# Hybrid network of feed-forward, two-branch attention, mLSTM and gated-recurrence layers

A Trainium2 kernel in Tile, and a series of changes to it. Each change is traced through the code, then its result is given.

The kernel keeps the 1024 by 512 activation as eight `act` tiles `h` in SBUF and passes them in turn through `ffn`, `mixer`, a second `ffn`, `mlstm`, `rglru` and a final norm. `wload` streams each weight block from HBM and divides it into a high and a low part, and `mm3` accumulates three matmuls per block into a PSUM bank. The vector and scalar engines evacuate the banks into SBUF tiles, most of them `act`, while the GpSimd engine does the powers, the masks and the diagonal scalings. Every buffer comes from a tagged pool with a fixed number of slots: 70 for `act`, eight for `bank`, four for each weight tag. Tile derives the waits between loads, engines and slot reuse from the reads and writes that it records.

## The inputs

The reference program's inputs, by name, type and shape:

~~~text
x: float32 [1, 512, 1024]
ffn1_norm: float32 [1, 1024]
ffn1_w_gate: float32 [1, 1024, 2816]
ffn1_w_up: float32 [1, 1024, 2816]
ffn1_w_down: float32 [1, 2816, 1024]
mix_norm: float32 [1, 1024]
w_in: float32 [1, 1024, 4352]
na_rpb: float32 [1, 8, 15, 31]
sink_logit: float32 [1, 8]
w_branch_a: float32 [1, 512, 1024]
w_branch_b: float32 [1, 512, 1024]
w_out: float32 [1, 1024, 1024]
ffn2_norm: float32 [1, 1024]
ffn2_w_gate: float32 [1, 1024, 2816]
ffn2_w_up: float32 [1, 1024, 2816]
ffn2_w_down: float32 [1, 2816, 1024]
final_norm: float32 [1024]
ln_g_2: float32 [2, 1024]
final_g_2: float32 [1024]
m_w_in_2: float32 [1, 1024, 6152]
m_conv_w_2: float32 [1, 4, 2048]
m_conv_b_2: float32 [1, 2048]
m_w_q_2: float32 [1, 4, 512, 256]
m_w_k_2: float32 [1, 4, 512, 256]
m_w_v_2: float32 [1, 4, 512, 512]
m_b_i_2: float32 [1, 4]
m_b_f_2: float32 [1, 4]
m_norm_w_2: float32 [1, 2048]
m_skip_2: float32 [1, 2048]
m_w_out_2: float32 [1, 2048, 1024]
r_w_in_2: float32 [1, 1024, 3072]
r_conv_w_2: float32 [1, 4, 1536]
r_conv_b_2: float32 [1, 1536]
r_w_a_2: float32 [1, 8, 192, 192]
r_b_a_2: float32 [1, 1536]
r_w_x_2: float32 [1, 8, 192, 192]
r_b_x_2: float32 [1, 1536]
r_lam_2: float32 [1, 1536]
r_w_out_2: float32 [1, 1536, 1024]
~~~

## The kernel

This version passes the check below.

~~~python
from contextlib import ExitStack
import concourse.bass as bass
import concourse.tile as tile
from concourse import mybir
from concourse.masks import make_identity
from concourse._compat import with_exitstack
F32 = mybir.dt.float32
F32R = mybir.dt.float32r
AF = mybir.ActivationFunctionType
ALU = mybir.AluOpType
PSUM = bass.MemoryType.PSUM
P = 128
T = 512
D = 1024
KD = D // P
FF = 2816
KF = FF // P
EPS = 1e-6
NEG = -1e30
BIG = 3e38
WU = 1024
VEC = {}
_n = 0
for _name, _w in (
    ("g1", 8), ("gm", 8), ("g2", 8), ("gf", 8), ("l0", 8), ("l1", 8), ("fin", 8),
    ("mcw", 64), ("mcb", 16), ("mnw", 16), ("msk", 16),
    ("rcw", 48), ("rcb", 12), ("rba", 12), ("rbx", 12), ("lam", 12),
    ("sink", 8), ("bi", 1), ("bf", 1),
):
    VEC[_name] = (_n, _w)
    _n += _w
NVEC = _n
@with_exitstack
def kernel_body(ctx: ExitStack, tc: tile.TileContext, a, out):
    nc = tc.nc
    V, S, G, PE = nc.vector, nc.scalar, nc.gpsimd, nc.tensor
    cp = ctx.enter_context(tc.tile_pool(name="cp", bufs=1))
    ap = ctx.enter_context(tc.tile_pool(name="ap", bufs=70))
    vp = ctx.enter_context(tc.tile_pool(name="vp", bufs=5))
    wp = ctx.enter_context(tc.tile_pool(name="wp", bufs=4))
    sp = ctx.enter_context(tc.tile_pool(name="sp", bufs=24))
    dp = ctx.enter_context(tc.tile_pool(name="dp", bufs=4))
    pp = ctx.enter_context(tc.tile_pool(name="pp", bufs=8, space=PSUM))
    def act_tile(dt=F32):
        return ap.tile([P, T], dt, tag="act", name="act")
    def bank():
        return pp.tile([P, T], F32, tag="bank", name="bank")
    def small(n):
        return sp.tile([P, 16], F32, tag="small", name="small")[:, :n]
    def f(t):
        return t.bitcast(F32)
    h = []
    for k in range(KD):
        t = act_tile()
        (S if k % 2 == 0 else G).dma_start(t, a["xT"][k * P : (k + 1) * P, :])
        h.append(t)
    vec = cp.tile([P, NVEC], F32, tag="vec", name="vec")
    G.dma_start(vec, a["vec"])
    def vc(name, i=0, n=None):
        o, w = VEC[name]
        return vec[:, o + i : o + i + (1 if n is None else n)]
    ident = cp.tile([P, P], F32, tag="ident", name="ident")
    make_identity(nc, ident)
    ones = cp.tile([P, T], F32, tag="ones", name="ones")
    V.memset(ones, 1.0)
    mhalf = cp.tile([P, 16], F32, tag="mhalf", name="mhalf")
    G.memset(mhalf, -0.5)
    def wload(src, cols=WU):
        raw = wp.tile([P, WU], F32, tag="raw", name="raw")
        nc.sync.dma_start(raw[:, :cols], src)
        hi = wp.tile([P, WU], F32R, tag="hi", name="hi")
        S.copy(hi[:, :cols], raw[:, :cols])
        lo = wp.tile([P, WU], F32R, tag="lo", name="lo")
        V.tensor_tensor(lo[:, :cols], raw[:, :cols], f(hi[:, :cols]), op=ALU.subtract)
        return hi, lo
    def mm3(ps, st, mv, start, stop):
        PE.matmul(ps, st[0], mv[0], start=start, stop=False)
        PE.matmul(ps, st[0], mv[1], start=False, stop=False)
        PE.matmul(ps, st[1], mv[0], start=False, stop=stop)
    def cut(pair, sl):
        return pair[0][:, sl], pair[1][:, sl]
    def split(x):
        hi = act_tile(F32R)
        S.copy(hi, x)
        lo = act_tile(F32R)
        V.tensor_tensor(lo, x, f(hi), op=ALU.subtract)
        return hi, lo
    def rowcol(t):
        return t.rearrange("p (r c) -> p r c", c=64)
    def colrow(t):
        return t.rearrange("p (c r) -> p r c", r=8)
    def operand(x, gain, perm=False):
        xs = []
        for k in range(KD):
            hi, lo = act_tile(F32R), act_tile(F32R)
            xi, hv, lv = (rowcol(x[k]), colrow(hi), colrow(lo)) if perm else (x[k], hi, lo)
            S.activation(hv, xi, AF.Copy, scale=gain[:, k : k + 1])
            V.scalar_tensor_tensor(lv, xi, gain[:, k : k + 1], f(hv), op0=ALU.mult, op1=ALU.subtract)
            xs.append((hi, lo))
        return xs
    def group(w, xs, ps=None, start=True, stop=True, base=0):
        if ps is None:
            ps = bank()
        n = len(xs)
        for k in range(n):
            c = (base + k) * P
            mm3(ps, cut(w, slice(c, c + P)), xs[k], start and k == 0, stop and k == n - 1)
        return ps
    def stats(x, perm=False):
        acc = None
        for k in range(KD):
            sq = act_tile()
            S.activation(sq, x[k], AF.Square)
            if k == KD - 1 and perm:
                t = act_tile()
                V.tensor_tensor(colrow(t), rowcol(sq), rowcol(acc), op=ALU.add)
                sq = t
            elif k:
                V.tensor_tensor(sq, sq, acc, op=ALU.add)
            acc = sq
        ps = bank()
        for b in range(4):
            PE.matmul(ps[:, b : b + 1], acc[:, b * P : (b + 1) * P], ones[:, :1], start=True, stop=True)
        ms = small(4)
        V.tensor_scalar(ms, ps[:, :4], 1.0 / D, EPS, op0=ALU.mult, op1=ALU.add)
        rs = small(4)
        G.tensor_tensor(rs, ms, mhalf[:, :4], op=ALU.pow)
        return rs, rows(rs)
    def rows(rs):
        ps = bank()
        for b in range(4):
            PE.matmul(ps[:, b * P : (b + 1) * P], rs[:, b : b + 1].to_broadcast([P, P]), ident, start=True, stop=True)
        rb = act_tile()
        V.tensor_copy(rb, ps)
        return rb
    def silu2(ps, rb):
        g = act_tile()
        V.tensor_tensor(g, ps, rb, op=ALU.mult)
        th = act_tile()
        S.activation(th, g, AF.Tanh, scale=0.5)
        s = act_tile()
        V.scalar_tensor_tensor(s, th, 1.0, g, op0=ALU.add, op1=ALU.mult)
        return s
    def ffn(x, gain, gu, dn):
        xs = operand(x, gain)
        _, rb = stats(x)
        pr = []
        for j in range(KF):
            pg = group(wload(gu[2 * j]), xs)
            pu = group(wload(gu[2 * j + 1]), xs)
            s = silu2(pg, rb)
            u = act_tile()
            V.tensor_tensor(u, pu, rb, op=ALU.mult)
            V.tensor_tensor(u, u, s, op=ALU.mult)
            pr.append(split(u))
        for o in range(KD):
            ps = bank()
            for k0 in range(0, KF, 8):
                k1 = min(KF, k0 + 8)
                w = wload(dn[o][:, k0 * P : k1 * P], (k1 - k0) * P)
                group(w, pr[k0:k1], ps, start=k0 == 0, stop=k1 == KF)
            V.scalar_tensor_tensor(x[o], ps, 0.25, x[o], op0=ALU.mult, op1=ALU.add)
    ffn(h, vc("g1", 0, 8), a["gu1"], a["dn1"])
    def mixer(x):
        xs = operand(x, vc("gm", 0, 8), perm=True)
        rs, rb = stats(x, perm=True)
        win = a["win"]
        qc, kc = [], []
        for i in range(4):
            ps = group(wload(win[i]), xs)
            t = act_tile()
            V.scalar_tensor_tensor(t, ps, 0.125, rb, op0=ALU.mult, op1=ALU.mult)
            qc.append(t)
        for i in range(4):
            ps = group(wload(win[4 + i]), xs)
            t = act_tile()
            V.tensor_tensor(t, ps, rb, op=ALU.mult)
            kc.append(t)
        vps = [bank() for _ in range(4)]
        for kk in range(4):
            w = wload(win[8 + kk])
            for b in range(4):
                for j in range(2):
                    k = 2 * kk + j
                    mm3(vps[b], cut(xs[k], slice(b * P, b * P + P)), cut(w, slice(j * T, (j + 1) * T)),
                        k == 0, k == KD - 1)
        va = []
        for b in range(4):
            t = act_tile()
            S.activation(t, vps[b], AF.Copy, scale=rs[:, b : b + 1])
            va.append(t)
        bias = []
        for i in range(6):
            t = act_tile()
            G.dma_start(t, a["bias"][i])
            bias.append(t)
        def softmax(ps, n, e, bt, nm, sm, i, init):
            sx = act_tile()
            V.tensor_tensor_reduce(sx[:, :n], ps, bt, scale=-1.0, scalar=init, op0=ALU.add, op1=ALU.min,
                                   accum_out=nm[:, i : i + 1])
            S.activation(e, sx[:, :n], AF.Exp, bias=nm[:, i : i + 1], scale=-1.0, accum_out=sm[:, i : i + 1])
        def diag(r):
            d = dp.tile([P, P], F32, tag="diag", name="diag")
            G.tensor_scalar(d, ident, r, None, op0=ALU.mult)
            return d
        ya = []
        for i in range(4):
            po = bank()
            for hf in range(2):
                for e in range(2):
                    ro = slice(64 * e, 64 * e + 64)
                    hd = slice((2 * i + e) * 64, (2 * i + e) * 64 + 64)
                    wid = (256, 256) if hf == 0 else (256, 128)
                    tot = sum(wid)
                    ps = bank()
                    for j in range(2):
                        b = 2 * hf + j
                        pj = ps[:, 256 * j : 256 * j + wid[j]]
                        if b < 3:
                            PE.matmul(pj, qc[i][ro, 64 + 128 * b : 192 + 128 * b], kc[i][ro, 128 * b : 128 * b + 256],
                                      start=True, stop=True)
                        else:
                            PE.matmul(pj[0:64], qc[i][ro, 0:64], kc[i][ro, 0:128], start=True, stop=True)
                            PE.matmul(pj[64:128], qc[i][ro, 448:512], kc[i][ro, 384:512], start=True, stop=True)
                    nm, sm, rc = small(2), small(2), small(2)
                    pm = act_tile()
                    for j in range(2):
                        if 2 * hf + j < 3:
                            bt = bias[i][:, e * 256 : e * 256 + 256]
                        else:
                            bt = bias[4 + i // 2][:, (2 * (i % 2) + e) * 128 : (2 * (i % 2) + e) * 128 + 128]
                        c = slice(256 * j, 256 * j + wid[j])
                        softmax(ps[:, c], wid[j], pm[:, c], bt, nm, sm, j, BIG)
                    V.reciprocal(rc, sm)
                    pt = bank()
                    dg = [diag(rc[:, j : j + 1]) for j in range(2)]
                    for c in range(0, tot, P):
                        PE.matmul(pt[:, c : c + P], pm[:, c : c + P], dg[c // 256], start=True, stop=True)
                    ptc = act_tile()
                    S.copy(ptc[:, :tot], pt[:, :tot])
                    for j in range(2):
                        b = 2 * hf + j
                        if b < 3:
                            for kb in range(2):
                                c = 256 * j + kb * P
                                PE.matmul(po[ro, 64 + 128 * b : 192 + 128 * b], va[b + kb][:, hd], ptc[:, c : c + P],
                                          start=kb == 0, stop=kb == 1)
                        else:
                            PE.matmul(po[ro, 0:64], va[0][:, hd], ptc[:, 256:320], start=True, stop=True)
                            PE.matmul(po[ro, 448:512], va[3][:, hd], ptc[:, 320:384], start=True, stop=True)
            ya.append(split(po))
        cos, sin = act_tile(), act_tile()
        G.dma_start(cos, a["rope"][0])
        G.dma_start(sin, a["rope"][1])
        def rope(ps, scale):
            t = act_tile()
            V.scalar_tensor_tensor(rowcol(t), colrow(ps), scale, colrow(rb), op0=ALU.mult, op1=ALU.mult)
            r = act_tile()
            for q in range(4):
                s = q ^ 1
                nc.sync.dma_start(r[32 * q : 32 * q + 32, :], t[32 * s : 32 * s + 32, :])
            V.tensor_tensor(r, r, sin, op=ALU.mult)
            V.tensor_tensor(t, t, cos, op=ALU.mult)
            V.tensor_tensor(t, t, r, op=ALU.add)
            return t
        kb_ = rope(group(wload(win[16]), xs), 1.0)
        qb = [rope(group(wload(win[12 + i]), xs), 0.125) for i in range(4)]
        ps = group(wload(win[17]), xs)
        t = act_tile()
        V.tensor_tensor(rowcol(t), colrow(ps), colrow(rb), op=ALU.mult)
        pv = bank()
        for b in range(4):
            PE.transpose(pv[:, b * P : (b + 1) * P], t[:, b * P : (b + 1) * P], ident)
        vb = act_tile()
        S.copy(vb, pv)
        def gate(i):
            ps = group(wload(win[i]), xs)
            g = act_tile()
            V.tensor_tensor(g, ps, rb, op=ALU.mult)
            S.activation(g, g, AF.Tanh, scale=0.5)
            return g
        ga = [gate(18 + o) for o in range(KD)]
        mask = act_tile()
        V.memset(mask[:, :384], 0.0)
        G.affine_select(mask[:, 0:128], mask[:, 0:128], pattern=[[1, 128]], compare_op=ALU.is_ge, fill=NEG,
                        base=0, channel_multiplier=-1)
        G.affine_select(mask[:, 256:384], mask[:, 256:384], pattern=[[-1, 128]], compare_op=ALU.is_ge, fill=NEG,
                        base=0, channel_multiplier=1)
        nsink = small(8)
        V.tensor_scalar(nsink, vc("sink", 0, 8), -1.0, None, op0=ALU.mult)
        yb = [(act_tile(F32R), act_tile(F32R)) for _ in range(4)]
        for nb in range(4):
            b0, b1 = max(0, nb - 1), min(4, nb + 2)
            n = (b1 - b0) * P
            mo = (b0 - nb + 1) * P
            po = bank()
            for g in range(2):
                ro = slice(64 * g, 64 * g + 64)
                nm, sm = small(4), small(4)
                es = []
                for i in range(4):
                    ps = bank()
                    PE.matmul(ps[:, :n], qb[i][ro, nb * P : nb * P + P], kb_[ro, b0 * P : b1 * P],
                              start=True, stop=True)
                    e = act_tile()
                    softmax(ps[:, :n], n, e[:, :n], mask[:, mo : mo + n], nm, sm, i,
                            nsink[:, 4 * g + i : 4 * g + i + 1])
                    es.append(e)
                rc = small(4)
                V.tensor_tensor(rc, nm, vc("sink", 4 * g, 4), op=ALU.add)
                S.activation(rc, rc, AF.Exp)
                V.tensor_tensor(rc, rc, sm, op=ALU.add)
                V.reciprocal(rc, rc)
                dg = [diag(rc[:, i : i + 1]) for i in range(4)]
                for kb in range(b0, b1):
                    pt = bank()
                    for i in range(4):
                        c = (kb - b0) * P
                        PE.matmul(pt[:, i * P : (i + 1) * P], es[i][:, c : c + P], dg[i], start=True, stop=True)
                    ptc = act_tile()
                    S.copy(ptc, pt)
                    PE.matmul(po[ro, :], vb[:, kb * P + 64 * g : kb * P + 64 * g + 64], ptc,
                              start=kb == b0, stop=kb == b1 - 1)
            for i in range(4):
                hv, lv = (colrow(z)[:, 2 * nb : 2 * nb + 2, :] for z in yb[i])
                pi = rowcol(po)[:, 2 * i : 2 * i + 2, :]
                S.copy(hv, pi)
                V.tensor_tensor(lv, pi, f(hv), op=ALU.subtract)
        gb = [gate(26 + o) for o in range(KD)]
        for br, gt, y in ((a["wba"], ga, ya), (a["wbb"], gb, yb)):
            for o2 in range(4):
                w = wload(br[o2])
                for j in range(2):
                    o = 2 * o2 + j
                    ps = group(w, y, base=4 * j)
                    V.scalar_tensor_tensor(gt[o], gt[o], 1.0, ps, op0=ALU.add, op1=ALU.mult)
        mg = []
        for o in range(KD):
            V.tensor_tensor(ga[o], ga[o], gb[o], op=ALU.add)
            mg.append(split(ga[o]))
        for o in range(KD):
            ps = group(wload(a["wout"][o]), mg)
            V.scalar_tensor_tensor(rowcol(x[o]), colrow(ps), 0.5, rowcol(x[o]), op0=ALU.mult, op1=ALU.add)
    mixer(h)
    ffn(h, vc("g2", 0, 8), a["gu2"], a["dn2"])
    def mlstm(x):
        g0 = small(8)
        V.tensor_tensor(g0, vc("gf", 0, 8), vc("l0", 0, 8), op=ALU.mult)
        xs = operand(x, g0)
        rs1, rb1 = stats(x)
        for k in range(KD):
            V.scalar_tensor_tensor(x[k], x[k], vc("gf", k), rb1, op0=ALU.mult, op1=ALU.mult)
        rs2, rb2 = stats(x)
        rs = small(4)
        V.tensor_tensor(rs, rs1, rs2, op=ALU.mult)
        rsh = small(4)
        V.tensor_scalar(rsh, rs, 0.5, None, op0=ALU.mult)
        rb = act_tile()
        V.tensor_tensor(rb, rb1, rb2, op=ALU.mult)
        nwh = small(16)
        V.tensor_scalar(nwh, vc("mnw", 0, 16), 0.5, None, op0=ALU.mult)
        skq = small(16)
        V.tensor_scalar(skq, vc("msk", 0, 16), 0.25, None, op0=ALU.mult)
        ps = group(wload(a["mif"]), xs)
        R = slice(0, 4)
        def row():
            return act_tile()[R, :]
        it, ft = row(), row()
        V.tensor_tensor(it, ps[0:4, :], rb[0:4, :], op=ALU.mult)
        V.tensor_scalar(it, it, vc("bi")[R], None, op0=ALU.add)
        V.tensor_tensor(ft, ps[32:36, :], rb[32:36, :], op=ALU.mult)
        V.tensor_scalar(ft, ft, vc("bf")[R], None, op0=ALU.add)
        t = row()
        V.scalar_tensor_tensor(t, ft, -1.0, ft, op0=ALU.mult, op1=ALU.max)
        S.activation(t, t, AF.Exp, scale=-1.0)
        l = log1p(t, row)
        V.scalar_tensor_tensor(ft, ft, 0.0, l, op0=ALU.min, op1=ALU.subtract)
        ct = row()
        V.tensor_tensor_scan(ct, ones[R, :], ft, 0.0, op0=ALU.mult, op1=ALU.add)
        gt = row()
        V.tensor_tensor(gt, it, ct, op=ALU.subtract)
        cm = row()
        V.tensor_tensor_scan(cm, ones[R, :], gt, 0.0, op0=ALU.mult, op1=ALU.max)
        mt = row()
        V.tensor_tensor(mt, ct, cm, op=ALU.add)
        ps = bank()
        for b in range(4):
            PE.transpose(ps[:, 4 * b : 4 * b + 4], gt[:, b * P : (b + 1) * P], ident[R, R])
            PE.transpose(ps[:, 16 + 4 * b : 20 + 4 * b], mt[:, b * P : (b + 1) * P], ident[R, R])
        gT = small(16)
        V.tensor_copy(gT, ps[:, 0:16])
        em = small(16)
        S.activation(em, ps[:, 16:32], AF.Exp, scale=-1.0)
        ys = []
        for hd in range(4):
            mh = a["mh"][hd]
            xm, xc2, xcs = [], [], []
            for j in range(4):
                ps = group(wload(mh[j]), xs)
                t = act_tile()
                V.tensor_tensor(t, ps, rb, op=ALU.mult)
                xm.append(split(t))
                c = conv(t, "mcw", 16, "mcb", 4 * hd + j)
                th = act_tile()
                S.activation(th, c, AF.Tanh, scale=0.5)
                V.scalar_tensor_tensor(c, th, 1.0, c, op0=ALU.add, op1=ALU.mult)
                xc2.append(c)
                xcs.append(split(c))
            vps = [bank() for _ in range(4)]
            for kk in range(2):
                w = wload(mh[14 + kk])
                for b in range(4):
                    for j in range(2):
                        k = 2 * kk + j
                        mm3(vps[b], cut(xm[k], slice(b * P, b * P + P)), cut(w, slice(j * T, (j + 1) * T)),
                            k == 0, k == 3)
            vt = []
            for b in range(4):
                t = vp.tile([P, T + 8], F32, tag="v", name="v")
                S.copy(t[:, :T], vps[b])
                G.memset(t[:, T : T + 1], 1.0)
                vt.append(t)
            qk = []
            for i in range(2):
                w = wload(mh[12 + i])
                w3 = tuple(z.rearrange("p (k m) -> p k m", k=4) for z in w)
                for m in range(2):
                    ps = bank()
                    for k in range(4):
                        mm3(ps, tuple(z[:, k, m * P : (m + 1) * P] for z in w3), xcs[k], k == 0, k == 3)
                    t = act_tile()
                    S.activation(t, ps, AF.Copy, scale=(1.0 / 32, 0.5)[i])
                    qk.append(t)
            z2 = []
            for j in range(4):
                z2.append(silu2(group(wload(mh[4 + j]), xs), rb))
            ops = [bank() for _ in range(4)]
            for kk in range(4):
                w = wload(mh[8 + kk])
                for b in range(4):
                    for j in range(2):
                        k = 2 * kk + j
                        mm3(ops[b], cut(xs[k], slice(b * P, b * P + P)), cut(w, slice(j * T, (j + 1) * T)),
                            k == 0, k == KD - 1)
            ot = []
            for b in range(4):
                t = act_tile()
                S.activation(t, ops[b], AF.Tanh, scale=rsh[:, b : b + 1])
                ot.append(t)
            ps = bank()
            PE.matmul(ps, ident[R, hd : hd + 1].to_broadcast([4, P]), cm, start=True, stop=True)
            cb = act_tile()
            V.tensor_copy(cb, ps)
            sm = []
            for s in range(4):
                n = T - s * P
                ps = bank()
                for k in range(2):
                    PE.matmul(ps[:, :n], qk[2 + k][:, s * P : s * P + P], qk[k][:, s * P :], start=k == 0, stop=k == 1)
                e = act_tile()
                V.tensor_scalar(e[:, :n], cb[:, s * P :], gT[:, 4 * s + hd : 4 * s + hd + 1], 0.0,
                                op0=ALU.subtract, op1=ALU.max)
                S.activation(e[:, :n], e[:, :n], AF.Exp, scale=-1.0)
                G.affine_select(e[:, :P], e[:, :P], pattern=[[1, P]], compare_op=ALU.is_ge, fill=0.0,
                                base=0, channel_multiplier=-1)
                V.tensor_tensor(e[:, :n], ps[:, :n], e[:, :n], op=ALU.mult)
                sm.append(e)
            s1, s2, dn, ss = small(4), small(4), small(4), small(4)
            qp = []
            for b in range(4):
                pa, pb = bank(), bank()
                for s in range(b + 1):
                    st = sm[s][:, (b - s) * P : (b - s) * P + P]
                    PE.matmul(pa[:, :256], st, vt[s][:, 0:256], start=s == 0, stop=s == b)
                    PE.matmul(pb[:, :257], st, vt[s][:, 256:513], start=s == 0, stop=s == b)
                V.tensor_copy(dn[:, b : b + 1], pb[:, 256:257])
                t = ot[b]
                V.scalar_tensor_tensor(t[:, :256], t[:, :256], 1.0, pa[:, :256], op0=ALU.add, op1=ALU.mult,
                                       accum_out=s1[:, b : b + 1])
                V.scalar_tensor_tensor(t[:, 256:], t[:, 256:], 1.0, pb[:, :256], op0=ALU.add, op1=ALU.mult,
                                       accum_out=s2[:, b : b + 1])
                qp.append(t)
            V.tensor_tensor(s1, s1, s2, op=ALU.add)
            V.tensor_scalar(s1, s1, -1.0 / T, None, op0=ALU.mult)
            for b in range(4):
                t = act_tile()
                S.activation(t, qp[b], AF.Square, bias=s1[:, b : b + 1], accum_out=ss[:, b : b + 1])
            w_ = small(4)
            V.scalar_tensor_tensor(dn, dn, -1.0, dn, op0=ALU.mult, op1=ALU.max)
            V.tensor_tensor(dn, dn, em.rearrange("p (b h) -> p h b", h=4)[:, hd, :], op=ALU.max)
            V.reciprocal(w_, dn)
            V.tensor_scalar(w_, w_, 0.5, None, op0=ALU.mult)
            V.tensor_tensor(ss, ss, w_, op=ALU.mult)
            V.tensor_tensor(ss, ss, w_, op=ALU.mult)
            V.tensor_scalar(ss, ss, 1.0 / T, EPS, op0=ALU.mult, op1=ALU.add)
            G.tensor_tensor(ss, ss, mhalf[:, :4], op=ALU.pow)
            V.tensor_tensor(w_, w_, ss, op=ALU.mult)
            for b in range(4):
                V.tensor_scalar(qp[b], qp[b], s1[:, b : b + 1], w_[:, b : b + 1], op0=ALU.add, op1=ALU.mult)
            for j in range(4):
                ps = bank()
                for b in range(4):
                    PE.transpose(ps[:, b * P : (b + 1) * P], qp[b][:, j * P : (j + 1) * P], ident)
                i = 4 * hd + j
                S.activation(xc2[j], xc2[j], AF.Copy, scale=skq[:, i : i + 1])
                V.scalar_tensor_tensor(xc2[j], ps, nwh[:, i : i + 1], xc2[j], op0=ALU.mult, op1=ALU.add)
                V.tensor_tensor(xc2[j], xc2[j], z2[j], op=ALU.mult)
                ys.append(split(xc2[j]))
            if hd % 2 == 1:
                for o in range(KD):
                    ps = group(wload(a["mo"][hd // 2][o]), ys)
                    V.tensor_tensor(x[o], ps, x[o], op=ALU.add)
                ys = []
    def log1p(y, mk):
        z = mk()
        V.tensor_scalar(z, y, 2.0, None, op0=ALU.add)
        V.reciprocal(z, z)
        V.tensor_tensor(z, z, y, op=ALU.mult)
        z2 = mk()
        V.tensor_tensor(z2, z, z, op=ALU.mult)
        p = mk()
        V.tensor_scalar(p, z2, 1.0 / 19, None, op0=ALU.mult)
        for d in range(17, 1, -2):
            V.scalar_tensor_tensor(p, p, 1.0 / d, z2, op0=ALU.add, op1=ALU.mult)
        V.scalar_tensor_tensor(p, p, 1.0, z, op0=ALU.add, op1=ALU.mult)
        V.tensor_scalar(p, p, 2.0, None, op0=ALU.mult)
        return p
    def conv(t, w, nt, b, i):
        c = act_tile()
        V.tensor_scalar(c, t, vc(w, 3 * nt + i), vc(b, i), op0=ALU.mult, op1=ALU.add)
        for j in range(2, -1, -1):
            s = 3 - j
            V.scalar_tensor_tensor(c[:, s:], t[:, : T - s], vc(w, j * nt + i), c[:, s:], op0=ALU.mult, op1=ALU.add)
        return c
    mlstm(h)
    def rglru(x):
        xs = operand(x, vc("l1", 0, 8))
        _, rb = stats(x)
        bah, bxh = small(12), small(12)
        V.tensor_scalar(bah, vc("rba", 0, 12), 0.5, None, op0=ALU.mult)
        V.tensor_scalar(bxh, vc("rbx", 0, 12), 0.5, None, op0=ALU.mult)
        lam = vc("lam", 0, 12)
        t = small(12)
        V.scalar_tensor_tensor(t, lam, -1.0, lam, op0=ALU.mult, op1=ALU.max)
        S.activation(t, t, AF.Exp, scale=-1.0)
        l = log1p(t, lambda: small(12))
        spl = small(12)
        V.tensor_scalar(spl, lam, -1.0, 0.0, op0=ALU.mult, op1=ALU.max)
        V.tensor_tensor(spl, spl, l, op=ALU.add)
        sp4, sp2 = small(12), small(12)
        V.tensor_scalar(sp4, spl, -4.0, None, op0=ALU.mult)
        V.tensor_scalar(sp2, spl, 2.0, None, op0=ALU.mult)
        blocks = ((0, 0), (1, 0), (0, 1), (1, 1), (2, 1), (1, 2), (2, 2))
        ys = []
        for p in range(4):
            xc, xcs = [], []
            for j in range(3):
                i = 3 * p + j
                ps = group(wload(a["rxr"][i]), xs)
                t = act_tile()
                V.tensor_tensor(t, ps, rb, op=ALU.mult)
                c = conv(t, "rcw", 12, "rcb", i)
                xc.append(c)
                xcs.append(split(c))
            z2 = [silu2(group(wload(a["rg"][3 * p + j]), xs), rb) for j in range(3)]
            gates = []
            for gi in range(2):
                w = wload(a["rgate"][p][gi], 7 * P)
                pss = []
                for m in range(3):
                    ps = bank()
                    bl = [n for n in range(7) if blocks[n][1] == m]
                    for n in bl:
                        mm3(ps, cut(w, slice(n * P, n * P + P)), xcs[blocks[n][0]], n == bl[0], n == bl[-1])
                    th = act_tile()
                    i = 3 * p + m
                    S.activation(th, ps, AF.Tanh, bias=(bah, bxh)[gi][:, i : i + 1], scale=0.5)
                    pss.append(th)
                gates.append(pss)
            tqs, avs = [], []
            for j in range(3):
                i = 3 * p + j
                av = act_tile()
                S.activation(av, gates[0][j], AF.Exp, bias=sp4[:, i : i + 1], scale=sp4[:, i : i + 1])
                tq = gates[0][j]
                S.activation(tq, gates[0][j], AF.Tanh, bias=sp2[:, i : i + 1], scale=sp2[:, i : i + 1])
                tqs.append(tq)
                avs.append(av)
            for j in range(3):
                S.activation(tqs[j], tqs[j], AF.Sqrt)
            for j in range(3):
                u = gates[1][j]
                V.scalar_tensor_tensor(u, u, 1.0, xc[j], op0=ALU.add, op1=ALU.mult)
                V.scalar_tensor_tensor(tqs[j], avs[j], 1.0, tqs[j], op0=ALU.add, op1=ALU.mult)
                V.tensor_tensor(u, u, tqs[j], op=ALU.mult)
                hs = tqs[j]
                V.tensor_tensor_scan(hs, avs[j], u, 0.0, op0=ALU.mult, op1=ALU.add)
                V.tensor_tensor(hs, hs, z2[j], op=ALU.mult)
                ys.append(split(hs))
            if p % 2 == 1:
                for o in range(KD):
                    ps = group(wload(a["ro"][p // 2][o], 6 * P), ys)
                    V.scalar_tensor_tensor(x[o], ps, 0.25, x[o], op0=ALU.mult, op1=ALU.add)
                ys = []
    rglru(h)
    _, rb = stats(h)
    for k in range(KD):
        t = act_tile()
        V.scalar_tensor_tensor(t, h[k], vc("fin", k), rb, op0=ALU.mult, op1=ALU.mult)
        (nc.sync if k % 2 == 0 else S).dma_start(out[k * P : (k + 1) * P, :], t)
def layouts(inputs):
    import numpy as np
    i = {k: np.asarray(v) for k, v in inputs.items()}
    def kt(w):
        k, m = w.shape
        return np.ascontiguousarray(w.reshape(k // P, P, m).transpose(1, 0, 2)).reshape(P, -1)
    def cols(w):
        return [kt(w[:, c : c + P]) for c in range(0, w.shape[1], P)]
    def kpairs(w):
        return [kt(w[k : k + 2 * P]) for k in range(0, w.shape[0], 2 * P)]
    a = {"xT": np.ascontiguousarray(i["x"][0].T)}
    for n in ("1", "2"):
        g, u = cols(i[f"ffn{n}_w_gate"][0]), cols(i[f"ffn{n}_w_up"][0])
        a["gu" + n] = np.stack([w for p in zip(g, u) for w in p])
        a["dn" + n] = np.stack(cols(i[f"ffn{n}_w_down"][0]))
    w = i["w_in"][0]
    perm = np.concatenate([np.r_[64 * h : 64 * h + 64, 256 + 64 * h : 256 + 64 * h + 64] for h in range(4)])
    a["win"] = np.stack(
        cols(w[:, 0:512]) + cols(w[:, 512:1024]) + kpairs(w[:, 1024:1536])
        + cols(w[:, 1536:2048][:, perm]) + cols(w[:, 2048:2304]) + cols(w[:, 2304:]))
    def two(w):
        c = cols(w)
        return np.stack([np.concatenate(c[j : j + 2], axis=1) for j in range(0, 8, 2)])
    a["wba"] = two(i["w_branch_a"][0])
    a["wbb"] = two(i["w_branch_b"][0][perm])
    a["wout"] = np.stack(cols(i["w_out"][0]))
    rpb = i["na_rpb"][0]
    r = np.arange(8)
    ro = r[None, :] - r[:, None] + 7
    c, y = np.arange(16), np.arange(32)
    co = y[None, :] - c[:, None] + 7
    ok = (y[None, :] >= c[:, None]) & (y[None, :] <= c[:, None] + 15)
    b = rpb[:, ro[None, :, None, :], np.where(ok, co, 0)[:, None, :, None]]
    b = np.where(ok[None, :, None, :, None], b, np.float32(NEG)).reshape(8, P, 256)
    b1 = b.reshape(4, 2, P, 256).transpose(0, 2, 1, 3).reshape(4, P, 512)
    ce, ye = np.r_[0:8, 56:64], np.arange(16)
    co = (np.where(ce < 8, 0, 48)[:, None] + ye[None, :]) - ce[:, None] + 15
    e = rpb[:, ro[None, :, None, :], co[:, None, :, None]].reshape(8, P, P)
    b2 = e.reshape(2, 4, P, P).transpose(0, 2, 1, 3).reshape(2, P, 512)
    a["bias"] = np.concatenate([b1, b2])
    half = 32
    inv = np.float32(10000.0) ** (-np.arange(half, dtype=np.float32) / np.float32(half))
    ang = np.arange(T, dtype=np.float32)[:, None] * inv[None, :].astype(np.float32)
    cos, sin = np.cos(ang).T, np.sin(ang).T
    a["rope"] = np.stack([np.concatenate([cos] * 4), np.concatenate([-sin, sin, -sin, sin])]).astype(np.float32)
    mw = i["m_w_in_2"][0]
    mif = np.zeros((D, P), np.float32)
    mif[:, 0:4] = mw[:, 6144:6148]
    mif[:, 32:36] = mw[:, 6148:6152]
    a["mif"] = kt(mif)
    a["mh"] = np.stack([
        np.stack(
            cols(mw[:, 512 * h : 512 * h + 512]) + cols(mw[:, 2048 + 512 * h : 2560 + 512 * h])
            + kpairs(mw[:, 4096 + 512 * h : 4608 + 512 * h])
            + [kt(i["m_w_q_2"][0, h]), kt(i["m_w_k_2"][0, h])] + kpairs(i["m_w_v_2"][0, h]))
        for h in range(4)])
    mo = i["m_w_out_2"][0]
    a["mo"] = np.stack([np.stack(cols(mo[:1024])), np.stack(cols(mo[1024:]))])
    rw = i["r_w_in_2"][0]
    a["rxr"] = np.stack(cols(rw[:, :1536]))
    a["rg"] = np.stack(cols(rw[:, 1536:]))
    blocks = ((0, 0), (1, 0), (0, 1), (1, 1), (2, 1), (1, 2), (2, 2))
    gt = []
    for p in range(4):
        for n in ("r_w_a_2", "r_w_x_2"):
            m = np.zeros((384, 384), np.float32)
            m[:192, :192] = i[n][0, 2 * p]
            m[192:, 192:] = i[n][0, 2 * p + 1]
            gt.append(np.concatenate([m[k * P : (k + 1) * P, c * P : (c + 1) * P] for k, c in blocks], axis=1))
    a["rgate"] = np.stack(gt).reshape(4, 2, P, 7 * P)
    rwo = i["r_w_out_2"][0]
    a["ro"] = np.stack([np.stack(cols(rwo[:768])), np.stack(cols(rwo[768:]))])
    def pv(v):
        return v.reshape(-1, P).T
    def head4(v):
        o = np.zeros((P, 1), np.float32)
        o[:4, 0] = v
        return o
    parts = {
        "g1": pv(i["ffn1_norm"][0]), "gm": pv(i["mix_norm"][0]), "g2": pv(i["ffn2_norm"][0]),
        "gf": pv(i["final_norm"]), "l0": pv(i["ln_g_2"][0]), "l1": pv(i["ln_g_2"][1]), "fin": pv(i["final_g_2"]),
        "mcw": np.concatenate([pv(i["m_conv_w_2"][0, j]) for j in range(4)], axis=1),
        "mcb": pv(i["m_conv_b_2"][0]), "mnw": pv(i["m_norm_w_2"][0]), "msk": pv(i["m_skip_2"][0]),
        "rcw": np.concatenate([pv(i["r_conv_w_2"][0, j]) for j in range(4)], axis=1),
        "rcb": pv(i["r_conv_b_2"][0]), "rba": pv(i["r_b_a_2"][0]), "rbx": pv(i["r_b_x_2"][0]),
        "lam": pv(i["r_lam_2"][0]), "sink": np.tile(i["sink_logit"][0][None, :], (P, 1)),
        "bi": head4(i["m_b_i_2"][0]), "bf": head4(i["m_b_f_2"][0]),
    }
    a["vec"] = np.concatenate([parts[n] for n in VEC], axis=1)
    return {k: np.ascontiguousarray(v) for k, v in a.items()}
def kernel(**inputs):
    import numpy as np
    import concourse.bacc as bacc
    from concourse.bass_utils import run_bass_kernel_spmd
    nc = bacc.Bacc("TRN2", target_bir_lowering=False, num_devices=1)
    lay = layouts(inputs)
    arrays = {f"in_{k}_dram": v for k, v in lay.items()}
    args = {
        k: nc.dram_tensor(f"in_{k}_dram", v.shape, mybir.dt.from_np(v.dtype), kind="ExternalInput").ap()
        for k, v in lay.items()
    }
    out = nc.dram_tensor("out_0_dram", (D, T), F32, kind="ExternalOutput").ap()
    with tile.TileContext(nc) as tc:
        kernel_body(tc, args, out)
    r = run_bass_kernel_spmd(nc, [arrays], core_ids=[0])
    got = r.results[0]["out_0_dram"]
    return np.ascontiguousarray(got.T)[None]
~~~

## The check

Each version is built for the chip and then run in the instruction-level simulator with its race detector on. The run must end, and the outputs must be finite and agree with the reference within bounds. A version can fail by a data race (a PSUM bank conflict among them), a semaphore race, a deadlock, NaN or inf, wrong values, a read of memory that it has not written, or a refusal by the build. The simulator fills memory that was never written with NaN and refuses most reads of bytes that still belong to an earlier tile. Tile gives a tile its slot at its first write; tiles of one tag take their slots in the order in which the code first writes them, while other ready work may be reordered; a deadlock over slots is found when the kernel is built.

## Change 1, to the kernel above

~~~diff
--- before.py
+++ after.py
@@ -35,7 +35,7 @@
     nc = tc.nc
     V, S, G, PE = nc.vector, nc.scalar, nc.gpsimd, nc.tensor
     cp = ctx.enter_context(tc.tile_pool(name="cp", bufs=1))
-    ap = ctx.enter_context(tc.tile_pool(name="ap", bufs=70))
+    ap = ctx.enter_context(tc.tile_pool(name="ap", bufs=50))
     vp = ctx.enter_context(tc.tile_pool(name="vp", bufs=5))
     wp = ctx.enter_context(tc.tile_pool(name="wp", bufs=4))
     sp = ctx.enter_context(tc.tile_pool(name="sp", bufs=24))
~~~

The change lowers the slot count of pool `ap`, which serves every `act` tile, from 70 to 50. Two things are to be checked: whether the `act` tiles held together in `mixer`, from `xs` through `ga` and `gb`, fit in 50 slots, and whether those held in `ffn`, namely `h`, `xs`, `rb`, the growing `pr` and the temporaries, fit in 50 slots.

In `mixer`, when `for nb in range(4):` begins, the `act` tiles still to be read are `x` 8, `xs` 16 and `rb` 1 (for `gb`), `ya` 8, `kb_` 1, `qb` 4, `vb` 1, `ga` 8 and `mask` 1: 48. The first group then keeps four `e` tiles, since `rc` needs all four sums. That is 52, so this place fails. It is met second: `ffn(h, vc("g1", 0, 8), a["gu1"], a["dn1"])` stands earlier, and `act` slots go out in code order.

In `ffn`, `h` 8, `xs` 16 and `rb` 1 make 25, none of them freed before `j` = 21. Each trip leaves two tiles in `pr`, last read by the loop over `o`. After twelve trips 49 slots are held. At `j` = 12, `g` takes the fiftieth, and `S.activation(th, g, AF.Tanh, scale=0.5)` needs one more for `th`.

`g` is freed only by `s`, which reads `th`. `u` comes later in the tag, so `pu` keeps its bank; the next `pg` and `pu` tiles fill all eight. PE then stops before the trips that free `xs` and `rb` and the matmuls that free `pr`. The circle is closed.

Verdict: it deadlocks.

Result: the version deadlocked.

~~~text
DeadlockException: Deadlock detected!
Tile act_1138 (needed by I-1139, InstActivation from kernel.py::140) is waiting for a slot of tag 'act' (without tag= or offset=, a tile's tag is its name) of pool 'ap' (bufs=50); all of that tag's slots are held by act_103, act_104, act_107, act_1070, act_1072, act_108, act_111, act_112, act_1136, act_115, act_116, act_119, act_120, act_123, act_124, act_127, act_128, act_131, act_132, act_172, act_245, act_247, act_320, act_322, act_395, act_397, act_470, act_472, act_545, act_547, act_620, act_622, act_695, act_697, act_76, act_770, act_772, act_78, act_80, act_82, act_84, act_845, act_847, [cut]
[cut]
~~~

## Change 2, to the kernel above

~~~diff
--- before.py
+++ after.py
@@ -35,16 +35,22 @@
     nc = tc.nc
     V, S, G, PE = nc.vector, nc.scalar, nc.gpsimd, nc.tensor
     cp = ctx.enter_context(tc.tile_pool(name="cp", bufs=1))
-    ap = ctx.enter_context(tc.tile_pool(name="ap", bufs=70))
+    ap = ctx.enter_context(tc.tile_pool(name="ap", bufs=50))
     vp = ctx.enter_context(tc.tile_pool(name="vp", bufs=5))
     wp = ctx.enter_context(tc.tile_pool(name="wp", bufs=4))
     sp = ctx.enter_context(tc.tile_pool(name="sp", bufs=24))
     dp = ctx.enter_context(tc.tile_pool(name="dp", bufs=4))
-    pp = ctx.enter_context(tc.tile_pool(name="pp", bufs=8, space=PSUM))
+    xp = ctx.enter_context(tc.tile_pool(name="xp", bufs=20))
+    pp = ctx.enter_context(tc.tile_pool(name="pp", bufs=4, space=PSUM))
+    qp = ctx.enter_context(tc.tile_pool(name="qp", bufs=4, space=PSUM))
     def act_tile(dt=F32):
         return ap.tile([P, T], dt, tag="act", name="act")
     def bank():
         return pp.tile([P, T], F32, tag="bank", name="bank")
+    def ctile(dt=F32):
+        return xp.tile([P, T], dt, tag="chain", name="chain")
+    def cbank():
+        return qp.tile([P, T], F32, tag="cbank", name="cbank")
     def small(n):
         return sp.tile([P, 16], F32, tag="small", name="small")[:, :n]
     def f(t):
@@ -79,10 +85,10 @@
         PE.matmul(ps, st[1], mv[0], start=False, stop=stop)
     def cut(pair, sl):
         return pair[0][:, sl], pair[1][:, sl]
-    def split(x):
-        hi = act_tile(F32R)
+    def split(x, mk=act_tile):
+        hi = mk(F32R)
         S.copy(hi, x)
-        lo = act_tile(F32R)
+        lo = mk(F32R)
         V.tensor_tensor(lo, x, f(hi), op=ALU.subtract)
         return hi, lo
     def rowcol(t):
@@ -109,16 +115,16 @@
     def stats(x, perm=False):
         acc = None
         for k in range(KD):
-            sq = act_tile()
+            sq = ctile()
             S.activation(sq, x[k], AF.Square)
             if k == KD - 1 and perm:
-                t = act_tile()
+                t = ctile()
                 V.tensor_tensor(colrow(t), rowcol(sq), rowcol(acc), op=ALU.add)
                 sq = t
             elif k:
                 V.tensor_tensor(sq, sq, acc, op=ALU.add)
             acc = sq
-        ps = bank()
+        ps = cbank()
         for b in range(4):
             PE.matmul(ps[:, b : b + 1], acc[:, b * P : (b + 1) * P], ones[:, :1], start=True, stop=True)
         ms = small(4)
@@ -127,10 +133,10 @@
         G.tensor_tensor(rs, ms, mhalf[:, :4], op=ALU.pow)
         return rs, rows(rs)
     def rows(rs):
-        ps = bank()
+        ps = cbank()
         for b in range(4):
             PE.matmul(ps[:, b * P : (b + 1) * P], rs[:, b : b + 1].to_broadcast([P, P]), ident, start=True, stop=True)
-        rb = act_tile()
+        rb = ctile()
         V.tensor_copy(rb, ps)
         return rb
     def silu2(ps, rb):
@@ -195,7 +201,7 @@
             G.dma_start(t, a["bias"][i])
             bias.append(t)
         def softmax(ps, n, e, bt, nm, sm, i, init):
-            sx = act_tile()
+            sx = ctile()
             V.tensor_tensor_reduce(sx[:, :n], ps, bt, scale=-1.0, scalar=init, op0=ALU.add, op1=ALU.min,
                                    accum_out=nm[:, i : i + 1])
             S.activation(e, sx[:, :n], AF.Exp, bias=nm[:, i : i + 1], scale=-1.0, accum_out=sm[:, i : i + 1])
@@ -205,14 +211,14 @@
             return d
         ya = []
         for i in range(4):
-            po = bank()
+            po = cbank()
             for hf in range(2):
                 for e in range(2):
                     ro = slice(64 * e, 64 * e + 64)
                     hd = slice((2 * i + e) * 64, (2 * i + e) * 64 + 64)
                     wid = (256, 256) if hf == 0 else (256, 128)
                     tot = sum(wid)
-                    ps = bank()
+                    ps = cbank()
                     for j in range(2):
                         b = 2 * hf + j
                         pj = ps[:, 256 * j : 256 * j + wid[j]]
@@ -223,7 +229,7 @@
                             PE.matmul(pj[0:64], qc[i][ro, 0:64], kc[i][ro, 0:128], start=True, stop=True)
                             PE.matmul(pj[64:128], qc[i][ro, 448:512], kc[i][ro, 384:512], start=True, stop=True)
                     nm, sm, rc = small(2), small(2), small(2)
-                    pm = act_tile()
+                    pm = ctile()
                     for j in range(2):
                         if 2 * hf + j < 3:
                             bt = bias[i][:, e * 256 : e * 256 + 256]
@@ -232,11 +238,11 @@
                         c = slice(256 * j, 256 * j + wid[j])
                         softmax(ps[:, c], wid[j], pm[:, c], bt, nm, sm, j, BIG)
                     V.reciprocal(rc, sm)
-                    pt = bank()
+                    pt = cbank()
                     dg = [diag(rc[:, j : j + 1]) for j in range(2)]
                     for c in range(0, tot, P):
                         PE.matmul(pt[:, c : c + P], pm[:, c : c + P], dg[c // 256], start=True, stop=True)
-                    ptc = act_tile()
+                    ptc = ctile()
                     S.copy(ptc[:, :tot], pt[:, :tot])
                     for j in range(2):
                         b = 2 * hf + j
@@ -248,7 +254,7 @@
                         else:
                             PE.matmul(po[ro, 0:64], va[0][:, hd], ptc[:, 256:320], start=True, stop=True)
                             PE.matmul(po[ro, 448:512], va[3][:, hd], ptc[:, 320:384], start=True, stop=True)
-            ya.append(split(po))
+            ya.append(split(po, ctile))
         cos, sin = act_tile(), act_tile()
         G.dma_start(cos, a["rope"][0])
         G.dma_start(sin, a["rope"][1])
~~~

The change cuts `ap` to 50 slots, divides the PSUM banks between `pp` and `qp`, and moves the tiles of `stats`, `rows`, `softmax` and the loop that builds `ya` to `ctile` and `cbank`. Two things are to be checked: whether the `act` tiles that `ffn` still holds together fit in 50 slots, and whether the `chain` tiles live in `mixer`, `ya` and `rb` included, fit in 20.

In `ffn`, `rb` now comes from `ctile`, so the standing `act` tiles are `h` 8 and `xs` 16: 24. `pr.append(split(u))` uses the default `mk=act_tile`, so each trip still adds two `act` tiles that are last read by the loop over `o`. After twelve trips 48 slots are held. At `j` = 12, `g` is the forty-ninth and `th` the fiftieth, and `V.scalar_tensor_tensor(s, th, 1.0, g, op0=ALU.add, op1=ALU.mult)` needs a fifty-first for `s`.

`g` and `th` are freed only by that instruction. Without `s` there is no `u`, so `pu` keeps its bank, and the next `pg`, `pu` and `pg` fill the four slots of `pp`. PE stops before the last trips that free `xs` and the matmuls that free `pr`. The circle is closed.

In `mixer`, `chain` holds `rb` 1, `ya` 8, and `sx`, `pm` and `ptc`: 12 of 20, which fits. The `act` tag fails there too: `x` 8, `xs` 16, `kb_` 1, `qb` 4, `vb` 1, `ga` 8, `mask` 1 and `yb` 8 make 47, and four `e` tiles make 51. The first `ffn` stands earlier in the code and stops first.

Verdict: it deadlocks.

Result: the version deadlocked.

~~~text
DeadlockException: Deadlock detected!
Tile act_1146 (needed by I-1147, InstTensorScalarPtr from kernel.py::148) is waiting for a slot of tag 'act' (without tag= or offset=, a tile's tag is its name) of pool 'ap' (bufs=50); all of that tag's slots are held by act_1001, act_1003, act_1076, act_1078, act_109, act_110, act_113, act_114, act_1142, act_1144, act_117, act_118, act_121, act_122, act_125, act_126, act_129, act_130, act_133, act_134, act_137, act_138, act_251, act_253, act_326, act_328, act_401, act_403, act_476, act_478, act_551, act_553, act_626, act_628, act_701, act_703, act_776, act_778, act_82, act_84, act_851, act_85 [cut]
[cut]
~~~

## Change 3, to the kernel above

~~~diff
--- before.py
+++ after.py
@@ -40,11 +40,17 @@
     wp = ctx.enter_context(tc.tile_pool(name="wp", bufs=4))
     sp = ctx.enter_context(tc.tile_pool(name="sp", bufs=24))
     dp = ctx.enter_context(tc.tile_pool(name="dp", bufs=4))
-    pp = ctx.enter_context(tc.tile_pool(name="pp", bufs=8, space=PSUM))
+    xp = ctx.enter_context(tc.tile_pool(name="xp", bufs=20))
+    pp = ctx.enter_context(tc.tile_pool(name="pp", bufs=4, space=PSUM))
+    qp = ctx.enter_context(tc.tile_pool(name="qp", bufs=4, space=PSUM))
     def act_tile(dt=F32):
         return ap.tile([P, T], dt, tag="act", name="act")
     def bank():
         return pp.tile([P, T], F32, tag="bank", name="bank")
+    def ctile(dt=F32):
+        return xp.tile([P, T], dt, tag="chain", name="chain")
+    def cbank():
+        return qp.tile([P, T], F32, tag="cbank", name="cbank")
     def small(n):
         return sp.tile([P, 16], F32, tag="small", name="small")[:, :n]
     def f(t):
~~~

The change lowers `pp` from eight PSUM slots to four and adds pools `xp` and `qp` with helpers `ctile` and `cbank`, which nothing calls. Two things are to be checked: whether the `bank` tiles held together, such as the four of `vps` or `ops`, never need a fifth slot before one is released, and whether the added pools leave the build within SBUF and PSUM.

`pp` has four slots, and a `bank` tile takes one at its first write, in code order. The widest sets are `vps` in `mixer`, and `vps` and `ops` in `mlstm`: four tiles each, filled from `xs` or `xm` and weights alone. No other `bank` tile is written inside those loops, and each of the four is freed by its own copy or activation, whose scale (`rs`, `rsh`) was computed earlier. Elsewhere fewer are needed: `pg` and `pu` are two, `pa` and `pb` are two, and both attention branches need `po`, one `ps` and one `pt`, since each `ps` is freed by its own `softmax` reads. Executed in code order, no point needs a fifth slot.

`ctile` and `cbank` are defined and never called, so no tile of tag `chain` or `cbank` exists, and a tag's slots are sized from its tiles. `xp` and `qp` therefore place nothing. SBUF keeps `ap` at 70 × 2 KiB = 140 KiB, `wp` at 48 KiB and under 20 KiB for the rest, within the 208 KiB that the Trainium skill's SBUF page gives as usable. PSUM uses four of eight banks.

Verdict: it passes the check.

Result: the version passed the check.

## Change 4, on top of change 3

~~~diff
--- before.py
+++ after.py
@@ -35,12 +35,13 @@
     nc = tc.nc
     V, S, G, PE = nc.vector, nc.scalar, nc.gpsimd, nc.tensor
     cp = ctx.enter_context(tc.tile_pool(name="cp", bufs=1))
-    ap = ctx.enter_context(tc.tile_pool(name="ap", bufs=70))
+    ap = ctx.enter_context(tc.tile_pool(name="ap", bufs=50))
     vp = ctx.enter_context(tc.tile_pool(name="vp", bufs=5))
     wp = ctx.enter_context(tc.tile_pool(name="wp", bufs=4))
     sp = ctx.enter_context(tc.tile_pool(name="sp", bufs=24))
     dp = ctx.enter_context(tc.tile_pool(name="dp", bufs=4))
-    xp = ctx.enter_context(tc.tile_pool(name="xp", bufs=20))
+    rp = ctx.enter_context(tc.tile_pool(name="rp", bufs=2))
+    xp = ctx.enter_context(tc.tile_pool(name="xp", bufs=18))
     pp = ctx.enter_context(tc.tile_pool(name="pp", bufs=4, space=PSUM))
     qp = ctx.enter_context(tc.tile_pool(name="qp", bufs=4, space=PSUM))
     def act_tile(dt=F32):
~~~

The change lowers `ap` from 70 slots to 50, lowers `xp` from 20 to 18, and adds a two-slot pool `rp`, without editing any tile allocation. Two things are to be checked: whether every tile that `ctile` and the new pool must supply has a slot, and whether the `act` tiles `ffn` holds together, `h`, `xs`, `rb` and `pr` among them, fit in 50 slots.

No printed line calls `ctile`, and no line calls `rp.tile`, so neither `xp` with 18 slots nor `rp` with two has a tile to supply. `rows` still makes `rb` with `act_tile()`. The first place asks for nothing and holds.

In `ffn`, `h` 8, `xs` 16 and `rb` 1 are 25 `act` tiles, none of them freed before the last trip, `j` = 21. Each trip adds a `hi` and a `lo` to `pr`, last read by the loop over `o`. Twelve trips make 25 + 24 = 49. At `j` = 12, `g` takes the fiftieth slot, and `S.activation(th, g, AF.Tanh, scale=0.5)` has none for `th`.

`g` is freed only after `s`, and `s` reads `th`. `u` is later in the same tag, so the `pu` of this trip keeps its bank; the next `pg`, `pu` and `pg` fill the four slots of `pp`, and the following `pu` waits. PE therefore never reaches the trips that would end the use of `xs` and `rb`, nor the `dn` matmuls that would free `pr`. Each holder waits on a tile behind `th`, and the build finds a deadlock.

Verdict: it deadlocks.

Result: the version deadlocked.

~~~text
DeadlockException: Deadlock detected!
Tile act_1147 (needed by I-1148, InstActivation from kernel.py::147) is waiting for a slot of tag 'act' (without tag= or offset=, a tile's tag is its name) of pool 'ap' (bufs=50); all of that tag's slots are held by act_1004, act_1006, act_1079, act_1081, act_112, act_113, act_1145, act_116, act_117, act_120, act_121, act_124, act_125, act_128, act_129, act_132, act_133, act_136, act_137, act_140, act_141, act_181, act_254, act_256, act_329, act_331, act_404, act_406, act_479, act_481, act_554, act_556, act_629, act_631, act_704, act_706, act_779, act_781, act_85, act_854, act_856, act_87, act [cut]
[cut]
~~~
